# A change to a kernel

A Trainium2 kernel in Tile. Each change is traced through the code before it is run; then its result is given, and at the end why.

## The inputs

From the reference program:

~~~python
D_MODEL = 1024
BATCH = 1
SEQ = 512
DEPTH = 2
DA_HEADS = 4
DA_QK_DIM = 64
DA_V_DIM = 2 * DA_QK_DIM
DA_ROT_DIM = DA_QK_DIM // 4
ROPE_THETA = 500000.0
Q_BLOCK = 128
RET_HEADS = 4
RET_QK_DIM = 32
RET_V_DIM = 2 * RET_QK_DIM
RET_THETA = 10000.0
RET_CHUNK = 128
POOL_GROUPS = 4
POOL_DIM = 64
POOL_WINDOWS = (2, 4, 8, 16)
DA_WIDTH = DA_HEADS * DA_V_DIM
RET_WIDTH = RET_HEADS * RET_V_DIM
POOL_WIDTH = POOL_GROUPS * POOL_DIM
MIX_WIDTH = DA_WIDTH + RET_WIDTH + POOL_WIDTH
SPLIT_SIZES = (DA_HEADS * 2 * DA_QK_DIM, DA_HEADS * 2 * DA_QK_DIM, DA_WIDTH,
               RET_HEADS * RET_QK_DIM, RET_HEADS * RET_QK_DIM, RET_WIDTH, RET_WIDTH,
               POOL_WIDTH)
IN_WIDTH = 2560
D_FF = 2816
CONV_WIDTH = 3
EPS = 1e-6
N_META = 16
GRID_W = 64
GLA_HEADS = 4
GLA_DK = 64
GLA_DV = 128
GLA_KEY = GLA_HEADS * GLA_DK
GLA_VAL = GLA_HEADS * GLA_DV
GLA_RANK = 16
GLA_TAU = 16.0
CHUNK = 64
ATT_HEADS = 8
ATT_KV_HEADS = 2
HEAD_DIM = 64
ATT_Q = ATT_HEADS * HEAD_DIM
def setup_inputs(seed=0):
    out = dict(first_inputs(seed))
    for name, value in second_inputs(seed + 1).items():
        if name != "x":
            out[name + "_2"] = value
    return out
def setup_inputs(seed=0):
    import zlib
    import numpy as np
    out = dict(_drawn_inputs(seed))
    spreads = {}
    factors = {'meta_tokens_2': 3.312,
     'norm_gains_2': 4.562,
     'gla_b2_2': 5.688,
     'gla_gn_2': 8.0,
     'q_norm_2': 8.0,
     'k_norm_2': 8.0,
     'b_merge_2': 8.0,
     'final_norm_2': 2.731}
    for name, (base, spread) in spreads.items():
        noise = np.random.default_rng([zlib.crc32(name.encode()), seed]).standard_normal(out[name].shape)
        drawn = base * np.exp(spread * noise) if base else spread * noise
        out[name] = __import__('jax').numpy.asarray(drawn.astype(out[name].dtype))
    for name, factor in factors.items():
        out[name] = (out[name] * factor).astype(out[name].dtype)
    return out
~~~

## The kernel

This version passes the check below. Parts that the changes do not touch are left out, as marked.

~~~python
import math
from contextlib import ExitStack
import numpy as np
import concourse.bacc as bacc
import concourse.bass as bass
import concourse.tile as tile
from concourse import mybir
from concourse._compat import with_exitstack
from concourse.bass_utils import run_bass_kernel_spmd
F32 = mybir.dt.float32
F32R = mybir.dt.float32r
BF16 = mybir.dt.bfloat16
# ... lines 13 to 15 left out
AX = mybir.AxisListType
PSUM = bass.MemoryType.PSUM
D = 1024
NX = 512
NMETA = 16
T2 = NX + NMETA
NK = 8
DFF = 2816
NF = DFF // 128
L = 2
EPS = 1e-6
LAM_INIT = [0.8 - 0.6 * math.exp(-0.3 * l) for l in range(L)]
V1 = 213
V2 = 48
SW8 = [i + 8 if i < 8 else (i - 8 if i < 16 else i) for i in range(32)]
SW16 = [(i + 16) % 32 for i in range(32)]
NSLOT = 62
FA = (1.5, 0.8), (1.5, 0.8)
FQ = 4.0, 4.0
LAG = 2
PO = ()
PR = 0
NO = 2
NR = 5
FRL = 1.5
FRN = 2.0
VG = 3
RG = 9
# ... lines 44 to 50 stand in the diff
VQ = 1
UO = ((0, 1, 2, 3),) * 3 + ((3, 2, 1, 0),)
FD = (1.3, 1.3, 1.3, 1.3, 1.3, 1.3)
MID = 4
class Net:
    def __init__(self, ctx, tc, d):
        nc = self.nc = tc.nc
        self.tc = tc
        self.d = d
        self.n = 0
        self.xp = ctx.enter_context(tc.tile_pool(name="xp", bufs=1))
        self.cp = ctx.enter_context(tc.tile_pool(name="cp", bufs=1))
        self.sp = ctx.enter_context(tc.tile_pool(name="sp", bufs=NSLOT))
        self.mp = ctx.enter_context(tc.tile_pool(name="mp", bufs=24))
        self.qp = ctx.enter_context(tc.tile_pool(name="qp", bufs=8))
        self.wp = ctx.enter_context(tc.tile_pool(name="wp", bufs=4))
        self.pstack = ctx.enter_context(ExitStack())
        self.block = 0
        self.filler = iter(())
# ... lines 70 to 75 stand in the diff
        self.xt = [self.xp.tile([128, T2], F32, name=f"xt{k}") for k in range(NK)]
        nc.scalar.dma_start(self.v1[:, : 2 * V1], d["vec1"])
        nc.gpsimd.dma_start(self.cst, d["cst"])
        nc.scalar.dma_start(self.v2, d["vec2"])
        self.pre = []
        self.ident = self.cst[:, 0:128]
        self.c1024 = self.cst[:, 128:129]
        self.c128 = self.cst[:, 129:130]
        self.hm64 = self.cst[:, 130:132]
    def begin(self, srcs, T, g):
        nc = self.nc
        ws = [self.wtiles() for _ in srcs]
        c = slice(0, T)
        xs = []
        for k in range(0, NK, 2):
            for i, ((raw, _, _), s) in enumerate(zip(ws, srcs)):
                o = 128 * k % WU
                nc.sync.dma_start(raw[128 * k // WU][:, o : o + 256], s[:, 128 * k : 128 * k + 256])
                if i == 0:
                    nc.sync.dma_start(self.xt[k][:, :NX], self.d["x"][k])
            nc.sync.dma_start(self.xt[k + 1][:, :NX], self.d["x"][k + 1])
        for k in range(NK):
            nc.gpsimd.dma_start(self.xt[k][:, NX:T2], self.d["meta"][k])
        for k in range(0, NK, 2):
            u, c2 = 128 * k // WU, slice(128 * k % WU, 128 * k % WU + 256)
            for w in ws[:1]:
                self.wsplit(*(t[u] for t in w), c2)
            xs.append(self.xsplit(k, g(k), c))
            for w in ws[1:]:
                self.wsplit(*(t[u] for t in w), c2)
            xs.append(self.xsplit(k + 1, g(k + 1), c))
        self.pre = [w[1:] for w in ws]
        for k in range(NK):
            self.sumsq(k, self.xt[k][:, c], c)
        return xs
    def nm(self, s):
        self.n += 1
        return f"{s}_{self.n}"
    def slot(self, name, dt=F32):
# ... lines 115 to 130 left out
    def P(self, name):
        return self.psP.tile([128, 2, 512], F32, tag="P", name=self.nm(name))
    def S(self, name):
        return self.psS.tile([128, 512], F32, tag="S", name=self.nm(name))
# ... lines 135 to 138 left out
    @staticmethod
    def flat(p):
        return p.rearrange("p a b -> p (a b)")[:, 256 : 256 + T2]
    def fill(self, us):
        while us > 0:
            c = next(self.filler, None)
            if c is None:
                return
            us -= c
    def need(self, *keys):
        for k in keys:
            while k not in self.got:
                if next(self.filler, None) is None and k not in self.got:
                    raise KeyError(k)
        r = [self.got.pop(k) for k in keys]
        return r if len(r) > 1 else r[0]
    def drain(self):
        for _ in self.filler:
            pass
    def table(self, f, r):
        self.nc.scalar.activation(self.small("tab")[:1, :1], r[:1, :1], f, scale=0.0)
    def wload(self, src):
        if self.pre:
            return self.pre.pop(0)
        w = []
        for c in range(0, src.shape[-1], WU):
            n = min(WU, src.shape[-1] - c)
            raw, hi, lo = (self.wtile(t) for t in ("raw", "whi", "wlo"))
            self.nc.sync.dma_start(raw[:, :n], src[:, c : c + n])
            self.wsplit(raw, hi, lo, slice(0, n))
            w.append((hi, lo))
        return tuple(zip(*w))
    def wtiles(self):
        return tuple([self.wtile(t) for _ in range(1024 // WU)] for t in ("raw", "whi", "wlo"))
    def wtile(self, n):
        return self.wp.tile([128, WU], F32 if n in ("raw", "sum") else F32R, tag=n, name=self.nm(n), bufs=WB[n])
    @staticmethod
# ... lines 176 to 183 stand in the diff
        h = self.slot(name + "h", F32R)
        l = self.slot(name + "l", F32R)
        nc.scalar.activation(h[:, :T], a, AF.Copy)
        nc.vector.tensor_tensor(out=l[:, :T], in0=a, in1=h[:, :T], op=ALU.subtract)
        return h, l
    def mm(self, *a, **k):
# ... lines 190 to 195 stand in the diff
        whole = T == NX and len(halves) == 2
        for i, (a, b) in enumerate(((wh, xh), (wh, xl), (wl, xh))):
            st, sp = first and i == 0, last and i == 2
            lh = self.wcol(a, wc, M)
            if whole:
                self.mm(ps[:M, :], lhsT=lh, rhs=b[:, :NX], start=st, stop=sp)
                continue
            for h in halves:
                c = slice(0, 256) if h == 0 else slice(256, T)
                if T == NX:
                    o = ps[:M, c]
                else:
                    o = ps[:M, 0, 256:512] if h == 0 else ps[:M, 1, 0 : T - 256]
                self.mm(o, lhsT=lh, rhs=b[:, c], start=st, stop=sp)
    def outs(self, n, T, name="g", tag=None):
        if self.block == 1:
            ps = [(tag or self.A)(name) for _ in range(n)]
            return [(p, p) for p in ps]
        ps = [self.P(name) for _ in range(n)]
        return [(p[:, 0, :], p[:, 0, :]) if T == NX else (p, self.flat(p)) for p in ps]
    def group(self, srcs, xs, T, ps, halves=((0, 1),), r=None):
        ws = [self.wload(c) for c in srcs]
        rb = None
        for hv in halves:
            for k in range(NK):
                for w, o in zip(ws, ps):
                    self.mm3(o[0], w, k * 128, xs[k], T, k == 0, k == NK - 1, halves=hv)
                if r is not None and hv is halves[-1] and k == MID:
                    rb = self.stats2(r, T)
        return rb
    def job(self, key, srcs, xs, T, evac, M=128):
        us = (6 * 0.113 if T == T2 else 3 * 0.216)
        res = []
        for i, src in enumerate(srcs):
            w = self.wload(src)
            p = self.outs(1, T, tag=self.block == 1 and self.F)[0]
            for k in range(NK):
                self.mm3(p[0], w, k * M, xs[k], T, k == 0, k == NK - 1, M)
                yield us
            res.append(evac(i, p[1]))
        self.got[key] = res[0] if len(res) == 1 else res
    def xsplit(self, k, g, c=slice(0, NX), dst=None):
        if g is None:
            return None
        nc = self.nc
        x = self.xt[k][:, c]
        h, l = dst or (self.slot("xh", F32R), self.slot("xl", F32R))
        nc.scalar.activation(h[:, c], x, AF.Copy, scale=g)
        nc.vector.scalar_tensor_tensor(out=l[:, c], in0=x, scalar=g, in1=h[:, c], op0=ALU.mult, op1=ALU.subtract)
        return h, l
    def sumsq(self, k, src, c):
        nc = self.nc
        if k == 0:
            if c.start == 0:
                self.acc = self.slot("acc")
            nc.scalar.activation(self.acc[:, c], src, AF.Square)
        else:
            sq = self.slot("sq")
            nc.scalar.activation(sq[:, c], src, AF.Square)
            nc.vector.tensor_tensor(out=self.acc[:, c], in0=self.acc[:, c], in1=sq[:, c], op=ALU.add)
    def finish(self, k, T, g):
        c = slice(0, T)
        r = self.xsplit(k, g(k), c)
        self.sumsq(k, self.xt[k][:, c], c)
        if self.forms is not None and NK // 2 <= k < NK - 1:
            self.form(k - NK // 2, T, g)
        return r
    def form(self, k, T, g):
        nc = self.nc
        a, b = slice(0, T // 2), slice(T // 2, T)
        x1, x2 = self.xt[k], self.xt[k + NK // 2]
        g1, g2 = g(k), g(k + NK // 2)
        t, u, v = self.slot("tt"), self.slot("tu"), self.slot("tv")
        stt = lambda o, i, s, j: nc.vector.scalar_tensor_tensor(
            out=o, in0=i, scalar=s, in1=j, op0=ALU.mult, op1=ALU.subtract
        )
        nc.scalar.activation(t[:, a], x1[:, a], AF.Copy, scale=g1)
        stt(u[:, a], x1[:, b], g1, t[:, a])
        stt(v[:, a], x2[:, b], g2, u[:, a])
        nc.vector.tensor_tensor(out=u[:, b], in0=v[:, a], in1=t[:, a], op=ALU.subtract)
        stt(v[:, b], x2[:, a], g2, v[:, a])
        self.forms.append((self.split(u[:, :T], "fu"), self.split(v[:, :T], "fv")))
    def compact(self, sq, blocks, col, ps, off=0, stride=1):
# ... lines 279 to 284 left out
    def rsqrt(self, ps, blocks, w, f=None, scale=None):
# ... lines 286 to 288 left out
        m0 = 4 * w
        t = self.small("rs_t")
        if meta:
            nc.gpsimd.memset(t[:, m0:n], 1.0)
        parts = [(128, blocks[0], min(blocks[-1] + 1, 4))] + ([(NMETA, 4, 5)] if meta else [])
        for p, b0, b1 in parts:
            o, i = t[:p, w * b0 : w * b1], ps[:p, w * b0 : w * b1]
            if f is not None:
# ... lines 297 to 300 left out
            if scale is None:
                nc.vector.tensor_scalar(out=o, in0=i, scalar1=EPS, scalar2=None, op0=ALU.add)
            else:
                nc.vector.tensor_scalar(out=o, in0=i, scalar1=scale, scalar2=EPS, op0=ALU.mult, op1=ALU.add)
# ... lines 305 to 309 left out
        nc.vector.tensor_scalar(
            out=y.bitcast(I32), in0=a.bitcast(I32), scalar1=-1, scalar2=0x5F3759DF, op0=ALU.mult, op1=ALU.add
# ... lines 312 to 314 left out
        nc.vector.scalar_tensor_tensor(out=b, in0=a, scalar=-10.0 / 3, in1=a, op0=ALU.add, op1=ALU.mult)
        nc.vector.scalar_tensor_tensor(out=y, in0=b, scalar=5.0, in1=y, op0=ALU.add, op1=ALU.mult)
        nc.vector.scalar_tensor_tensor(out=a, in0=y, scalar=-0.5 * 0.375**3, in1=y, op0=ALU.mult, op1=ALU.mult)
        nc.vector.tensor_tensor(out=a, in0=a, in1=t, op=ALU.mult)
        nc.vector.scalar_tensor_tensor(out=y, in0=a, scalar=1.5 * 0.375, in1=y, op0=ALU.add, op1=ALU.mult)
# ... lines 320 to 333 left out
    def bc_ps(self, T):
        return self.S("bc") if T == NX else self.flat(self.P("bc"))
    def stats(self, T):
        ps = self.S("ssq")
# ... lines 338 to 340 left out
    def stats2(self, r, T):
        rb = self.slot("rbc")
        for bl in (range(4),) if T == NX else (range(4), (4,)):
            bc = self.S("bc")
# ... lines 345 to 347 left out
            self.nc.scalar.copy(rb[:, t0 : t0 + n], bc[:, :n])
        return rb
    def mul_r(self, ps, rb, name):
        T = ps.shape[-1]
        t = self.slot(name)
        self.nc.vector.tensor_tensor(out=t[:, :T], in0=ps, in1=rb[:, :T], op=ALU.mult)
        return t
    def rope(self, t, C, Sn, mask, T, name, pool=None):
# ... lines 356 to 359 left out
        (pool or nc.vector).tensor_tensor(out=o[:, :T], in0=t[:, :T], in1=C[:, :T], op=ALU.mult)
        nc.vector.tensor_tensor(out=s[:, :T], in0=s[:, :T], in1=Sn[:, :T], op=ALU.mult)
        nc.vector.tensor_tensor(out=o[:, :T], in0=o[:, :T], in1=s[:, :T], op=ALU.add)
        return o
    def load(self, name, src, n):
        t = self.slot(name)
        self.nc.gpsimd.dma_start(t[: src.shape[0], :n], src)
# ... lines 367 to 369 left out
    def evac_y(self, m, ps, c, gcol, y=None):
# ... lines 371 to 373 left out
        nc.scalar.activation(y[:, c], ps, AF.Copy, scale=gcol(m))
        return y
    def out1(self, srcs, ks, ins, ys, gcol, next_g, tn):
        nc = self.nc
        m0 = NK - len(srcs)
        ws = [[self.wload(s) for s in src] for src in srcs]
        ps = [[self.A("oh") for _ in srcs] for _ in range(2)]
        H = (slice(0, 256), slice(256, NX))
        rb = self.slot("rbp")
        for hf in range(2):
            c = H[hf]
            bl = (2 * hf, 2 * hf + 1)
            for i in range(len(srcs)):
                for n, (wi, col, k) in enumerate(ks):
                    self.mm3(
                        ps[hf][i], ws[i][wi], col, ins[k], NX, n == 0, n == len(ks) - 1, halves=(hf,)
# ... lines 390 to 392 left out
                self.evac_y(m0 + i, ps[hf][i][:, c], c, gcol, ys[m0 + i])
            pss = self.S("ssy")
            self.compact(self.acc, bl, self.c1024, pss)
            r = self.rsqrt(pss, bl, 1)
            bc = self.S("bcy")
            self.bcast(r, bl, bc)
            nc.scalar.copy(rb[:, c], bc[:, c])
        for hf in range(2):
            c = H[hf]
            cn = slice(256, tn) if hf else c
            if hf == 0:
                xs = []
            for k in range(NK):
                nc.vector.tensor_tensor(out=ys[k][:, c], in0=ys[k][:, c], in1=rb[:, c], op=ALU.mult)
                nc.vector.tensor_tensor(out=self.xt[k][:, c], in0=self.xt[k][:, c], in1=ys[k][:, c], op=ALU.add)
                if hf == 0:
                    xs.append((self.slot("xh", F32R), self.slot("xl", F32R)))
                self.xsplit(k, next_g(k), cn, xs[k])
# ... lines 411 to 413 left out
    def mixer1(self, l, xs):
        nc, d = self.nc, self.d
        wi = d["w_in"]
        T = NX
# ... lines 418 to 430 left out
        ps = self.outs(3, T)
        r = self.stats(NX)
        hv = ((0, 1),) if l == 0 else ((0,), (1,))
        rb = self.group([wi[l, 0], wi[l, 1], wi[l, 4]], xs, T, ps[:3], halves=hv, r=r)
# ... lines 435 to 524 left out
        def pool_half(i, p):
# ... lines 526 to 528 left out
            cur, sh, lo = u, 1, 0
            sums = []
            for _ in range(2 * i + 2):
                lo = lo + sh
# ... lines 533 to 536 left out
                cur, sh = s, sh * 2
# ... lines 538 to 565 left out
        pend = []
# ... lines 567 to 654 left out
        def s1(h, i):
# ... lines 656 to 660 left out
            qb = slice(n - 128, n)
            st = self.small("dst")
            scs = []
            for m in range(2):
                a = slice(64 * m, 64 * m + 64)
# ... lines 666 to 670 left out
                nc.vector.reduce_max(out=st[:, m : m + 1], in_=sc[:, :n], axis=AX.X)
            return st, scs
        def sB(h, i, st, scs):
# ... lines 674 to 677 left out
            p = [self.slot("dp") for _ in range(2)]
            for m in range(2):
                nc.scalar.activation(
                    p[m][:, :n], scs[m][:, :n], AF.Exp, scale=r8[:, i : i + 1], bias=st[:, 2 + m : 3 + m],
# ... lines 682 to 687 left out
            nc.vector.scalar_tensor_tensor(
                out=p[0][:, :n], in0=p[1][:, :n], scalar=st[:, 8:9], in1=p[0][:, :n], op0=ALU.mult, op1=ALU.add
# ... lines 690 to 692 left out
        def s2(h, i, p):
            n = 128 * (i + 1)
            tr = self.S("dtr")
# ... lines 696 to 698 left out
        def sD(h, i, tr):
            n = 128 * (i + 1)
            at = self.slot("dat")
            nc.scalar.copy(at[:, :n], tr[:, :n])
            return at
        od = {}
        def s3(h, i, at):
            if i == UO[h][0]:
                od[h] = self.S("od"), self.small("dss")
            o, ss = od[h]
            c = slice(128 * i, 128 * i + 128)
            for j in range(i + 1):
                nc.tensor.matmul(
                    o[:, c], lhsT=at[:, 128 * j : 128 * j + 128], rhs=vda[j][:, 128 * h : 128 * h + 128],
                    start=j == 0, stop=j == i,
                )
        def s4(h, i):
# ... lines 716 to 721 left out
            for _ in range(2):
                nc.vector.tensor_tensor(out=ss[:, 0:4], in0=ss[:, 0:4], in1=r1, op=ALU.mult)
            rv = self.rsqrt(ss, B4, 1, scale=1.0 / 128)
# ... lines 725 to 731 left out
        def fin2(os):
            tr = self.S("dto")
            for b in B4:
                c = slice(128 * b, 128 * b + 128)
# ... lines 736 to 738 left out
            nc.scalar.activation(h[:, V], tr, AF.Copy, scale=g)
            nc.vector.scalar_tensor_tensor(
                out=l[:, V], in0=tr, scalar=g, in1=h[:, V], op0=ALU.mult, op1=ALU.subtract
# ... lines 742 to 745 left out
        def wo_group(ms, tag):
            p = self.outs(len(ms), T, "wo", tag)
            w = [self.wload(d["w_out"][l, m]) for m in ms]
            wouts[ms] = (p, w)
            for n, k in enumerate(worder[:7]):
                while len(o_da) <= k if k < 4 else k not in mixl:
                    yield 1e9
                src = o_da[k] if k < 4 else mixl[k]
                for j in range(len(ms)):
                    self.mm3(p[j][0], w[j], 128 * k, src, T, n == 0, False)
                    yield 0.65
        def tail_jobs(t):
            yield from t
            yield from wo_group((0, 1), self.F)
# ... lines 760 to 765 left out
        def step(op, n):
            if not 0 <= n < N:
                return
            if op == "A":
                st_[n] = s1(*un[n])
            elif op == "B":
                st_[n] = sB(*un[n], *st_[n])
            elif op == "C":
                st_[n] = s2(*un[n], st_[n])
            elif op == "D":
                st_[n] = sD(*un[n], st_[n])
            elif op == "E":
                s3(*un[n], st_.pop(n))
            elif op == "F":
                f = s4(*un[n])
                if f:
                    q4.append((n, f))
            elif q4 and n >= q4[0][0]:
                fin2(q4.pop(0)[1])
        for n in range(N + 5):
            if n == RG:
                ret_gate()
            for o in ORD.split():
# ... lines 789 to 792 left out
        while q4:
            fin2(q4.pop(0)[1])
        self.fill(1e8)
        for _ in wo_group((2, 3), self.A):
            pass
        ys = []
        gcol = self.c1(l, 8)
        for ms in ((0, 1), (2, 3)):
            p, w = wouts[ms]
            for j, m in enumerate(ms):
                self.mm3(p[j][0], w[j], 128 * 3, o_da[3], T, False, True)
                ys.append(self.evac_y(m, p[j][1], V, gcol))
        mix = o_da + o_ret + o_pool
        p = self.outs(2, T, "wo")
        for j, m in enumerate((4, 5)):
            w = self.wload(d["w_out"][l, m])
            for n, k in enumerate(worder):
                self.mm3(p[j][0], w, 128 * k, mix[k], T, n == 0, n == NK - 1)
# ... lines 811 to 814 left out
    def mlp1(self, l, xs, next_g, tn):
        nc, d = self.nc, self.d
        V = slice(0, NX)
# ... lines 818 to 820 left out
        acts, pend = [], []
        def conv(m):
            cs = []
            for c, u in zip((m, m + NF), pend[m]):
                o = self.slot("cc")
                nc.scalar.activation(o[:, V], u[:, 16:T2], AF.Identity, scale=w2(c), bias=cb(c))
                for s, w in ((15, w1), (14, w0)):
                    nc.vector.scalar_tensor_tensor(
                        out=o[:, V], in0=u[:, s : s + NX], scalar=w(c), in1=o[:, V], op0=ALU.mult, op1=ALU.add
# ... lines 830 to 833 left out
            acts.append(self.split(cs[1][:, V], "ca"))
        self.psum(1)
        for m in range(NF):
            if m == 0:
                p4 = self.outs(4, NX, "up")
                p2 = self.outs(2, NX, "up", self.F)
                r = self.stats(NX)
                src = [up[l, i // 2 + NF * (i % 2)] for i in range(6)]
                self.group(src[:4], xs, NX, p4, halves=((0,), (1,)))
                self.group(src[4:5], xs, NX, p2[:1])
                rb = self.group(src[5:], xs, NX, p2[1:], r=r)
            if m < 3:
                ps = (p4 + p2)[2 * m : 2 * m + 2]
            else:
                ps = self.outs(2, NX, "up")
                for i in range(2):
                    self.group([up[l, m + NF * i]], xs, NX, ps[i : i + 1])
            us = []
            for p in ps:
                u = self.slot("cu")
                nc.gpsimd.memset(u[:, 14:16], 0.0)
                nc.vector.tensor_tensor(out=u[:, 16:T2], in0=p[1], in1=rb[:, V], op=ALU.mult)
                us.append(u)
            pend.append(us)
            if m >= 2:
                conv(m - 2)
        conv(NF - 2)
        conv(NF - 1)
        ys = []
        gcol = self.c1(l, 24)
        srcs = lambda m: d["w_down"][l, m]
        for m in range(NK - 1):
            p = self.outs(1, NX, "dn")[0]
            self.down(srcs(m), acts, NX, p)
            ys.append(self.evac_y(m, p[1], V, gcol))
        return self.out1(
            [[srcs(NK - 1)]], [(0, 128 * k, k) for k in range(NF)], acts, ys, gcol, next_g, tn
        )
    def down(self, src, acts, T, p):
        n = len(acts)
        for k in range(n):
            if 128 * k % WU == 0:
                w = self.wload(src[:, 128 * k : min(128 * k + WU, 128 * n)])
# ... lines 877 to 910 stand in the diff
            for i, (a, b) in enumerate(((0, 0), (0, 1), (1, 0))):
                self.mm(
# ... lines 913 to 957 stand in the diff
            r = self.stats(T)
            for n in (3,) + (1,) * (NR - 3):
                ps = self.outs(n, T, "gu")
                o = len(done)
                last = o + n == NR
                hv = ((0,), (1,)) if n > 1 else ((0, 1),)
                rb = self.group(srcs[o : o + n], xs, T, ps, halves=hv, r=r if last else None)
                for p in ps:
                    if last:
                        done.append(p[1])
                        continue
# ... lines 969 to 1044 stand in the diff
        ps = [self.outs(1, NX, "dn")[0][0] for _ in range(2)]
        m = NK - 1
        for hf in range(2):
            c = slice(256 * hf, 256 * hf + 256)
            bl = (2 * hf, 2 * hf + 1)
            n = len(acts)
            for k in range(n):
                self.mm3(ps[hf], ws, 128 * k, acts[k], NX, k == 0, k == n - 1, halves=(hf,))
            xv = self.xt[m][:, c]
            nc.vector.scalar_tensor_tensor(out=xv, in0=ps[hf][:, c], scalar=0.5, in1=xv, op0=ALU.mult, op1=ALU.add)
            self.sumsq(m, xv, c)
            pss = self.S("ssq")
            self.compact(self.acc, bl, self.c1024, pss)
            bc = self.S("bc")
            self.bcast(self.rsqrt(pss, bl, 1), bl, bc)
            self.finals(out, bc, c)
    def finals(self, out, rb, c):
        nc = self.nc
        for k in range(NK):
            y = self.slot("fy")
            nc.vector.scalar_tensor_tensor(
                out=y[:, c], in0=self.xt[k][:, c], scalar=self.v2[:, 2 * V2 + k : 2 * V2 + k + 1],
                in1=rb[:, c], op0=ALU.mult, op1=ALU.mult,
            )
            (nc.sync if k % 2 else nc.scalar).dma_start(out[k][:, c], y[:, c])
    def mixer2(self, l, xs, next_g):
        nc, d = self.nc, self.d
        last = l == L - 1
        T = T2
        TO = NX if last else T2
        B5 = range(5)
        BO = range(4 if last else 5)
        self.psum(2)
        w2 = d["w_in2"]
        PERM = lambda b: (128, b * 128) if b < 4 else (NMETA, NX)
        ropc = self.load("ropc", d["rope_ax"][0], T)
        rops = self.load("rops", d["rope_ax"][1], T)
        ps = self.outs(2, T)
        r = self.stats(T)
        rb = self.group([w2[l, 0], w2[l, 1]], xs, T, ps, r=r)
# ... lines 1085 to 1094 left out
        def to_tok(t, blocks):
            p = self.P("tt")
# ... lines 1097 to 1101 left out
        va = [self.slot("va") for _ in range(4)]
        vam = self.slot("vam")
        def evac_t(name):
            return lambda i, p: self.mul_r(p, rb, name)
        def evac_raw(i, p):
            t = self.slot("qx")
            nc.scalar.copy(t, p)
            return t
        def evac_lr(i, p):
            lr = self.slot("lr")
            nc.vector.tensor_tensor(out=lr[:32], in0=p[:32], in1=rb[:32], op=ALU.mult)
            nc.gpsimd.memset(lr[32:33, :], 1.0)
            return lr
        def put_v(h, t):
            p = to_tok(t, B5)
            for b in range(4):
                nc.scalar.copy(va[b][:, 128 * h : 128 * h + 128], p[:, 0, 128 * b : 128 * b + 128])
            nc.scalar.copy(vam[:NMETA, 128 * h : 128 * h + 128], p[:NMETA, 1, :128])
        def gate(i, m):
            g = self.need(("g", i, m))
            nc.scalar.activation(g[:, :TO], g[:, :TO], AF.Sigmoid, bias=self.c2(l, 32 + 8 * i)(m))
            return g
        def jobs():
            for j in range(1, 4):
                yield from self.job(("q", j), [w2[l, 2 + j]], xs, T, evac_raw)
            yield from self.job("lr", [d["w_lr"][l]], xs, T, evac_lr, M=32)
            for i in range(2):
                yield from self.job(("qa", i), [w2[l, 6 + i]], xs, T, evac_t("qa"))
                yield from self.job(("ka", i), [w2[l, 8 + i]], xs, T, evac_t("ka"))
            pend = None
            for h in range(4):
                yield from self.job("tva", [w2[l, 10 + h]], xs, T, evac_t("tva"))
                if pend:
                    put_v(*pend)
                    yield 0.6
                pend = (h, self.got.pop("tva"))
            yield from self.job(("r", 0), [w2[l, 14]], xs, TO, evac_t("ra"))
            put_v(*pend)
            self.got["v"] = True
            for h in range(1, 4):
                yield from self.job(("r", h), [w2[l, 14 + h]], xs, TO, evac_t("ra"))
            for i in (1, 0):
                for m in range(NK):
                    yield from self.job(("g", i, m), [w2[l, 18 + 8 * i + m]], xs, TO, evac_t("gg"))
            for m in range(NK):
                p = self.outs(1, TO, "pb")[0]
                w = self.wload(d["w_pab"][l, m][:, 512:])
                for k in range(4):
                    self.mm3(p[0], w, 128 * k, o_b[k], TO, k == 0, k == 3)
                    yield 0.68
# ... lines 1152 to 1155 left out
        def qk_norm(t, name):
            sq = self.slot("qsq")
            nc.scalar.activation(sq, t, AF.Square)
            vs = self.S("qva")
# ... lines 1160 to 1167 left out
        def q_ready(j, t):
# ... lines 1169 to 1173 left out
            if not last:
                bc = self.S("bcm")
# ... lines 1176 to 1178 left out
        tv = self.mul_r(ps[1][1], rb, "tv")
        k_raw = self.slot("kraw")
        nc.scalar.copy(k_raw, ps[0][1])
# ... lines 1182 to 1192 left out
        mq32 = None if last else self.sq128("mq32")
        qx = {0: q_ready(0, self.need(("q", 0)))}
        p = to_tok(tv, B5)
        vb, vbm = self.slot("vb"), self.sq128("vbm")
        nc.scalar.copy(vb[:, :NX], p[:, 0, :])
        nc.scalar.copy(vbm[:NMETA, :], p[:NMETA, 1, :128])
        self.fill(FQ[l])
        kst = []
        for hf in range(2):
            a, o = slice(64 * hf, 64 * hf + 64), slice(64 - 64 * hf, 128 - 64 * hf)
            kh, kl = self.slot("kh", F32R), self.slot("kl", F32R)
            nc.scalar.activation(kh[a], kx[a], AF.Copy)
            nc.vector.tensor_tensor(out=kl[a], in0=kx[a], in1=kh[a], op=ALU.subtract)
            nc.scalar.activation(kh[o], kx[a], AF.Copy)
            nc.scalar.activation(kl[o], kl[a], AF.Copy)
# ... lines 1208 to 1210 left out
        def q_stack(q):
            res = []
            for hf in range(2):
                a, o = slice(64 * hf, 64 * hf + 64), slice(64 - 64 * hf, 128 - 64 * hf)
                s = self.slot("qst", F32R)
                nc.scalar.activation(s[a], q[a], AF.Copy)
                nc.vector.tensor_tensor(out=s[o], in0=q[a], in1=s[a], op=ALU.subtract)
                res.append(s)
            return res
        def s1(sc, terms):
            for jj, kc in ((0, slice(0, 256)), (1, slice(256, T2))):
                o = sc[:, 0, 256:512] if jj == 0 else sc[:, 1, 0 : T2 - 256]
                ops = [(q, kk) for q, hf in terms for kk in kst[hf]]
                for i, (q, kk) in enumerate(ops):
                    nc.tensor.matmul(o, lhsT=q, rhs=kk[:, kc], start=i == 0, stop=i == len(ops) - 1)
        def softmax(sc, scale, nscale):
            st = self.small("st")
            f = self.flat(sc)
            nc.vector.reduce_max(out=st[:, 0:1], in_=f, axis=AX.X)
            nc.vector.tensor_scalar(out=st[:, 1:2], in0=st[:, 0:1], scalar1=nscale, scalar2=None, op0=ALU.mult)
            p = self.slot("pp")
            nc.scalar.activation(p, f, AF.Exp, scale=scale, bias=st[:, 1:2], accum_out=st[:, 2:3])
# ... lines 1233 to 1235 left out
        def s2(sc, p):
            tr = self.S("ptr")
# ... lines 1238 to 1242 left out
            nc.scalar.copy(pt[:, :NX], tr)
            nc.scalar.copy(ptm[:NMETA, :], trm)
            return pt, ptm
        def s3(o, ptp, n=128):
            for b in range(5):
                for hf in range(2):
                    a = slice(64 * hf, 64 * hf + 64)
                    pt, ptm = ptp[hf]
                    c = slice(0, 128) if n == 128 else a
# ... lines 1252 to 1255 left out
        def evac_o(j, o):
            h, lo = self.slot("obh", F32R), self.slot("obl", F32R)
            nc.scalar.activation(h[:, :NX], o, AF.Copy)
            nc.vector.tensor_tensor(out=lo[:, :NX], in0=o, in1=h[:, :NX], op=ALU.subtract)
            o_b.append((h, lo))
# ... lines 1261 to 1266 left out
        for n in range(N + 4):
# ... lines 1268 to 1295 left out
            if 0 <= m < N:
# ... lines 1297 to 1301 left out
                elif u[2] == 1:
                    j, i, _ = u
# ... lines 1304 to 1309 left out
        if not last:
            for j in range(4):
                h, lo = o_b[j]
# ... lines 1313 to 1320 left out
        gt, ab = [], []
# ... lines 1322 to 1331 left out
        for b in B5:
            n, _ = PERM(b)
            nc.scalar.activation(ab[b][:n, :512], ab[b][:n, :512], AF.Exp, scale=-1.0)
        for b in B5:
            n, _ = PERM(b)
# ... lines 1337 to 1346 left out
        qd, kd, sm = {}, {}, {}
# ... lines 1348 to 1481 left out
        def g5(h, s, sm_):
# ... lines 1483 to 1487 left out
            parts = [(p, 0, NX)]
# ... lines 1489 to 1517 left out
        new = []
        for m in range(NK):
# ... lines 1520 to 1527 left out
            xv = self.xt[m][:, :TO]
# ... lines 1529 to 1535 left out
def tile_model(ctx: ExitStack, tc: tile.TileContext, d, out, stages=ALL):
# ... lines 1537 to 1545 left out
    first = stages[0]
# ... lines 1547 to 1553 left out
    xs = net.begin(w0[first[0]](*first[1:]), T0, g_of[first[0]](*first[1:]))
    for i, s in enumerate(stages):
# ... lines 1556 to 1564 left out
        net.next_forms = [] if nx[0] == "f2" else None
# ... lines 1566 to 1573 left out
        else:
            end = nx[0] == "end"
# ... lines 1576 to 1586 left out
def constants():
# ... lines 1588 to 1600 left out
    def table(rot, width, theta, reps):
# ... lines 1602 to 1605 left out
        C = np.ones((width, NX), f)
        S = np.zeros((width, NX), f)
# ... lines 1608 to 1629 left out
    C = np.ones((64, T2), f)
    S = np.zeros((64, T2), f)
# ... lines 1632 to 1736 left out
~~~

## The check

Each version is built for the chip and then run in the instruction-level simulator with its race detector on. The run must end, and the outputs must be finite and agree with the reference within bounds. A version can fail by a data race, a semaphore race, a deadlock, NaN or inf, wrong values, a read of memory that it has not written, or a refusal by the build. The simulator fills memory that was never written with NaN and refuses most reads of bytes that still belong to an earlier tile. Tile gives a tile its slot at its first write; tiles of one tag take their slots in the order in which the code first writes them, while other ready work may be reordered; a deadlock over slots is found when the kernel is built.

## Change 1, to the kernel above

~~~diff
--- before.py
+++ after.py
@@ -44,7 +44,9 @@
 FG = (2.5, 1.0)
 FR = 0.0
 WU = 512
-WB = {"raw": 6, "sum": 3, "whi": 9, "wlo": 9}
+WB = {"raw": 6, "sum": 5, "whi": 8, "wlo": 8}
+LEAD = 6
+USES = {"p1": ("a",), "p2": ("b",), "p6": ("s2",), "p5": ("s1",), "p7": ("s3",), "p4": ("d",), "p3": ("s4",), "g": "ab", "u": "cd"}
 ROUNDS = (8, 16, NF)
 DIRECT = (0, 3, 7, 11, 15, 18, 21)
 ORD = "f A0 B0 C1 D1 f E2 F2 G3"
@@ -70,6 +72,7 @@
         self.got = {}
         self.forms = None
         self.pinned = False
+        self.last = {}
         self.cst = self.cp.tile([128, 144], F32, name="cst")
         self.v2 = self.cp.tile([128, 2 * V2 + 8], F32, name="v2")
         self.v1 = self.slot("v1")
@@ -176,8 +179,9 @@
     def wcol(w, c, n):
         return w[c // WU][:, c % WU : c % WU + n]
     def wsplit(self, raw, hi, lo, c):
-        self.nc.scalar.activation(hi[:, c], raw[:, c], AF.Copy)
-        self.nc.vector.tensor_tensor(out=lo[:, c], in0=raw[:, c], in1=hi[:, c], op=ALU.subtract)
+        h = self.nc.scalar.activation(hi[:, c], raw[:, c], AF.Copy)
+        l = self.nc.vector.tensor_tensor(out=lo[:, c], in0=raw[:, c], in1=hi[:, c], op=ALU.subtract)
+        return h, l
     def split(self, a, name):
         nc = self.nc
         T = a.shape[-1]
@@ -190,6 +194,13 @@
         i = self.nc.tensor.matmul(*a, **k)
         if self.pinned:
             self.tc.keep_in_program_order(i)
+    def queue(self, key, i):
+        if key in self.last:
+            self.tc.add_manual_dep(
+                i.ins, self.last[key], mybir.DependencyInfo(mybir.DependencyClass.NoSync, mybir.DependencyReason.DATA),
+                reason="queue",
+            )
+        self.last[key] = i.ins.name
     def mm3(self, ps, w, wc, xs, T, first, last, M=128, halves=(0, 1)):
         wh, wl = w
         xh, xl = xs
@@ -877,34 +888,30 @@
             self.mm3(p[0], w, 128 * k % WU, acts[k], T, k == 0, k == n - 1)
     def c2(self, l, off):
         return lambda k: self.v2[:, l * V2 + off + k : l * V2 + off + k + 1]
-    def pair(self, gsrc, usrc):
+    def parts_of(self, gsrc, usrc):
         nc = self.nc
-        C = slice(0, WU)
-        raw = []
-        for src in (gsrc, usrc):
-            for h in range(2):
-                raw.append(self.wtile("raw"))
-                nc.sync.dma_start(raw[-1], src[:, WU * h : WU * h + WU])
-        a, b, c, d = raw
-        def parts(t):
+        t = {}
+        def get(n):
+            if n in t:
+                return t[n]
+            if n in "abcd":
+                h = slice(WU * (n in "bd"), WU * (n in "bd") + WU)
+                t[n] = self.wtile("raw")
+                self.queue("raw", nc.sync.dma_start(t[n], (gsrc if n in "ab" else usrc)[:, h]))
+            else:
+                i, j = {"s1": "cd", "s2": ("s1", "a"), "s3": "ac", "s4": ("b", "s2")}[n]
+                i, j = get(i), get(j)
+                t[n] = self.wtile("sum")
+                op = ALU.add if n == "s1" else ALU.subtract
+                self.queue("sum", nc.vector.tensor_tensor(out=t[n], in0=i, in1=j, op=op))
+            return t[n]
+        def parts(n):
             h, l = self.wtile("whi"), self.wtile("wlo")
-            self.wsplit(t, h, l, C)
+            ih, il = self.wsplit(get(n), h, l, slice(0, WU))
+            self.queue("whi", ih)
+            self.queue("wlo", il)
             return h, l
-        def sum_(i, j, op=ALU.subtract):
-            t = self.wtile("sum")
-            nc.vector.tensor_tensor(out=t, in0=i, in1=j, op=op)
-            return t
-        w = {"a": parts(a), "b": parts(b)}
-        s1 = sum_(c, d, ALU.add)
-        s2 = sum_(s1, a)
-        w["s2"] = parts(s2)
-        s3 = sum_(a, c)
-        w["s1"] = parts(s1)
-        s4 = sum_(b, s2)
-        w["s3"] = parts(s3)
-        w["d"] = parts(d)
-        w["s4"] = parts(s4)
-        return w
+        return parts
     def prod(self, o, w, xs, c, first):
         for k in range(NK // 2):
             l = slice(128 * k, 128 * k + 128)
@@ -913,45 +920,98 @@
                     o, lhsT=w[a][:, l], rhs=xs[k][b][:, c], start=first and k == 0 and i == 0,
                     stop=k == NK // 2 - 1 and i == 2, skip_group_check=not first,
                 )
-    def strassen(self, w, xs, T, rb, act):
+    def whole(self, i, xs, T, rb, act):
+        ps = {}
+        def one(o):
+            def go(w):
+                p = self.outs(1, T, "gu")[0]
+                w = tuple(zip(*w))
+                for k in range(NK):
+                    self.mm3(p[0], w, k * 128, xs[k], T, k == 0, k == NK - 1)
+                ps[o] = self.mul_r(p[1], rb, "f" + o)
+                if o == "u":
+                    act(i, ps["g"], ps["u"], False)
+            return go
+        return {"g": one("g"), "u": one("u")}
+    def strassen(self, i, xs, T, rb, act):
         nc = self.nc
         h = T // 2
         a, b = slice(0, h), slice(h, T)
         x1, x2 = xs[: NK // 2], xs[NK // 2 :]
         f1, f2 = zip(*self.forms)
-        pa = self.P("yx")
-        Y, X = pa[:, 0, :h], pa[:, 1, :h]
         s, u = self.slot("fg"), self.slot("fu")
         tt = lambda o, i, j, op: nc.vector.tensor_tensor(out=o, in0=i, in1=j, op=op)
-        self.prod(Y, w["a"], x1, a, True)
-        nc.scalar.copy(s[:, a], Y)
-        self.prod(X, w["b"], x2, a, True)
-        tt(s[:, a], X, s[:, a], ALU.add)
-        yield
-        self.prod(Y, w["s2"], f2, a, False)
-        nc.scalar.copy(s[:, b], Y)
-        yield
-        pz = self.P("z")
-        Z = pz[:, 0, :h]
-        self.prod(Z, w["s1"], f1, a, True)
-        self.prod(Y, w["s3"], f1, b, False)
-        nc.scalar.copy(u[:, b], Y)
-        tt(u[:, b], Z, u[:, b], ALU.add)
-        yield
-        self.prod(Y, w["d"], f2, b, False)
-        tt(u[:, b], u[:, b], rb[:, b], ALU.mult)
-        tt(u[:, a], Y, rb[:, a], ALU.mult)
-        yield
-        self.prod(Z, w["s4"], x2, b, False)
-        tt(s[:, b], Z, s[:, b], ALU.add)
-        act(s, u, True)
-        yield
+        ps = {}
+        def p1(w):
+            Y = ps["Y"] = self.P("y")[:, 0, :h]
+            self.prod(Y, w[0], x1, a, True)
+            nc.scalar.copy(s[:, a], Y)
+        def p2(w):
+            X = self.S("x")[:, :h]
+            self.prod(X, w[0], x2, a, True)
+            tt(s[:, a], X, s[:, a], ALU.add)
+        def p6(w):
+            self.prod(ps["Y"], w[0], f2, a, False)
+            nc.scalar.copy(s[:, b], ps["Y"])
+        def p5(w):
+            Z = ps["Z"] = self.P("z")[:, 0, :h]
+            self.prod(Z, w[0], f1, a, True)
+        def p7(w):
+            self.prod(ps["Y"], w[0], f1, b, False)
+            nc.scalar.copy(u[:, b], ps["Y"])
+            tt(u[:, b], ps["Z"], u[:, b], ALU.add)
+        def p4(w):
+            self.prod(ps["Y"], w[0], f2, b, False)
+            tt(u[:, b], u[:, b], rb[:, b], ALU.mult)
+            tt(u[:, a], ps["Y"], rb[:, a], ALU.mult)
+        def p3(w):
+            self.prod(ps["Z"], w[0], x2, b, False)
+            tt(s[:, b], ps["Z"], s[:, b], ALU.add)
+            act(i, s, u, True)
+        return {"p1": p1, "p2": p2, "p6": p6, "p5": p5, "p7": p7, "p4": p4, "p3": p3}
+    @staticmethod
+    def product_order(kinds):
+        LAT = 24
+        need = {"p6": ("p1",), "p5": ("p1",), "p7": ("p6", "p5"), "p4": ("p7",), "p3": ("p7",), "p2": ("p1",)}
+        takes, frees = {"p1", "p5", "g", "u"}, {"p4", "p3", "g", "u"}
+        left = [(m, o) for m, kd in enumerate(kinds) for o in (("p1", "p2", "p6", "p5", "p7", "p4", "p3") if kd == "7" else ("g", "u"))]
+        end, out, t = {}, [], 0
+        hold = []
+        while left:
+            first = left[0][0]
+            best = None
+            for m, o in left:
+                if m > first + 1:
+                    break
+                at = max([t] + [end[m, d] + (0 if (d, o) in (("p1", "p2"), ("p1", "p5"), ("p5", "p7")) else LAT) for d in need.get(o, ()) if (m, d) in end])
+                if any((m, d) not in end for d in need.get(o, ())):
+                    continue
+                if o in takes:
+                    busy = [f for f in hold if f is None or f > t]
+                    if len(busy) >= 3:
+                        if None in busy and sum(f is None for f in busy) >= 3:
+                            continue
+                        at = max(at, sorted(f for f in busy if f is not None)[len(busy) - 3])
+                if best is None or at < best[0]:
+                    best = (at, m, o)
+            at, m, o = best
+            t = at + (48 if o in ("g", "u") else 12)
+            end[m, o] = t
+            left.remove((m, o))
+            if o in takes:
+                hold = [f for f in hold if f is None or f > at]
+                hold.append(t + LAT if o in ("g", "u") else None)
+            elif o in frees:
+                hold.remove(None)
+                hold.append(t + LAT)
+            out.append((m, o))
+        return out
     def ffn2(self, l, f, xs, g, next_g, out=None):
         nc, d = self.nc, self.d
         T = NX if (l, f) == (L - 1, 1) else T2
         self.psum(2)
         gw, uw, dw = d["ffn_g"][l, f], d["ffn_u"][l, f], d["ffn_d"][l, f]
-        acts = []
+        acts = {}
         srcs = [w for m in range(NF) for w in (gw[m], uw[m])]
         done = []
         if (l, f) == (0, 0):
@@ -969,76 +1029,68 @@
                     t = self.slot("gur")
                     nc.scalar.copy(t[:, :T], p[1])
                     done.append(t[:, :T])
-        def act(s, u, scale):
+        def act(i, s, u, scale):
             if scale:
                 nc.vector.tensor_tensor(out=s[:, :T], in0=s[:, :T], in1=rb[:, :T], op=ALU.mult)
             nc.scalar.activation(s[:, :T], s[:, :T], AF.Silu)
             nc.vector.tensor_tensor(out=s[:, :T], in0=s[:, :T], in1=u[:, :T], op=ALU.mult)
-            acts.append(self.split(s[:, :T], "fa"))
-        pend = iter(())
+            acts[i] = self.split(s[:, :T], "fa")
         new = []
-        seven = lambda m: m < NF and not (m in DIRECT or done[2 * m : 2 * m + 2])
-        wp = {}
-        def ahead(m):
-            if m not in wp and seven(m):
-                wp[m] = self.pair(srcs[2 * m], srcs[2 * m + 1])
+        seven = lambda m: not (m in DIRECT or done[2 * m : 2 * m + 2])
         def forms():
             for k in range(len(self.forms), NK // 2):
                 self.form(k, T, g)
         if done:
             forms()
-        for m in range(NF):
-            ahead(m)
-            self.pinned = m > 0
-            if seven(m):
-                if seven(m + 1) and m + 1 not in ROUNDS:
-                    ahead(m + 1)
-                cur = self.strassen(wp.pop(m), xs, T, rb, act)
-                next(cur)
-                next(pend, None)
-                next(cur)
-                next(pend, None)
-                next(cur)
-                pend = cur
-            else:
+        m0 = 0
+        for m1 in ROUNDS:
+            ms = list(range(m0, m1))
+            for m in ms[: 1 if not m0 and not done else (NR + 1) // 2 if not m0 else 0]:
                 ps = done[2 * m : 2 * m + 2]
-                o = 2 * m + len(ps)
-                if m == 0 and not ps:
+                if not ps:
                     ps = self.outs(2, T, "gu")
                     r = self.stats(T)
                     rb = self.group(srcs[:2], xs, T, ps, r=r)
                     forms()
                     ps = [p[1] for p in ps]
-                for i in range(o, 2 * m + 2):
-                    if len(ps) == 2:
-                        break
+                elif len(ps) == 1:
                     p = self.outs(1, T, "gu")
-                    self.group([srcs[i]], xs, T, p)
-                    ps.append(p[0][1])
-                    for _ in pend:
-                        pass
-                act(self.mul_r(ps[0], rb, "fg"), self.mul_r(ps[1], rb, "fu"), False)
-            if m + 1 in ROUNDS:
-                for _ in pend:
-                    pass
-                o = m + 1 - len(acts)
-                fin = m == NF - 1
+                    self.group([srcs[2 * m + 1]], xs, T, p)
+                    ps = ps + [p[0][1]]
+                act(m, self.mul_r(ps[0], rb, "fg"), self.mul_r(ps[1], rb, "fu"), False)
+                ms = ms[1:]
+            self.pinned = True
+            get, w, do = {}, {}, {}
+            order = self.product_order(["7" if seven(m) else "2" for m in ms])
+            for n in range(len(order) + LEAD):
+                if n < len(order):
+                    i, o = order[n]
+                    if i not in get:
+                        get[i] = self.parts_of(srcs[2 * ms[i]], srcs[2 * ms[i] + 1])
+                    w[i, o] = [get[i](p) for p in USES[o]]
+                if n >= LEAD:
+                    i, o = order[n - LEAD]
+                    m = ms[i]
+                    if i not in do:
+                        f = self.strassen if seven(m) else self.whole
+                        do[i] = f(m - m0, xs, T, rb, act)
+                    do[i][o](w.pop((i, o)))
+            self.pinned = False
+            fin = m1 == NF
+            if fin:
+                self.forms = self.next_forms
+            dsrc = lambda i: dw[i][:, 128 * m0 : 128 * m1]
+            for i in range(NK - 1 if fin and out is not None else NK):
+                p = self.outs(1, T, "dn")[0]
+                self.down(dsrc(i), acts, T, p)
+                xv = self.xt[i][:, :T]
+                nc.vector.scalar_tensor_tensor(out=xv, in0=p[1], scalar=0.5, in1=xv, op0=ALU.mult, op1=ALU.add)
                 if fin:
-                    self.forms = self.next_forms
-                dsrc = lambda i: dw[i][:, 128 * o : 128 * m + 128]
-                for i in range(NK - 1 if fin and out is not None else NK):
-                    p = self.outs(1, T, "dn")[0]
-                    self.down(dsrc(i), acts, T, p)
-                    xv = self.xt[i][:, :T]
-                    nc.vector.scalar_tensor_tensor(
-                        out=xv, in0=p[1], scalar=0.5, in1=xv, op0=ALU.mult, op1=ALU.add
-                    )
-                    if fin:
-                        new.append(self.finish(i, T, next_g))
-                if fin and out is not None:
-                    self.ending(out, self.wload(dsrc(NK - 1)), acts)
-                acts.clear()
-        self.pinned = False
+                    new.append(self.finish(i, T, next_g))
+            if fin and out is not None:
+                self.ending(out, self.wload(dsrc(NK - 1)), acts)
+            acts.clear()
+            m0 = m1
         return new
     def ending(self, out, ws, acts):
         nc = self.nc
~~~

### Trace

1. The diff, hunk by hunk.
- `WB`: sum 3 to 5, whi and wlo 9 to 8. `LEAD = 6` and `USES` are new.
- `self.last = {}` is new. `wsplit` returns its two instructions. `queue` adds NoSync edges for raw, sum, whi and wlo.
- `pair` becomes `parts_of`, which makes raws, sums and splits on demand.
- `strassen` becomes seven closures: Y and Z in tag P, X in tag S. `whole` does direct g/u products.
- `product_order` computes a static order. `ffn2` runs by rounds, with `acts` a dict.

2. Space. Old tiles of [128, 512] 4-byte data: 6+3+9+9 = 27. New: 6+5+8+8 = 27. There is no growth.

3. Operands and algebra. `n in "abcd"` picks gsrc for a, b and usrc for c, d; `n in "bd"` takes columns 512:1024. That matches the old raw list. s1 = c+d, s2 = s1-a, s3 = a-c and s4 = b-s2, as removed. Product inputs also match: Y gets a·x1a, s2·f2a, s3·f1b, d·f2b; X gets b·x2a; Z gets s1·f1a, s4·x2b. Each split is (h, l), so `w[0]` is what `prod` indexes. `whole` turns [(h0,l0),(h1,l1)] into ((h0,h1),(l0,l1)), the form `wcol` indexes.

4. Does the emitted order respect the data? `need` for p3 lists only p7, yet p3 calls `act(i, s, u, True)`, which also reads what p2, p6 and p4 wrote. The scheduler has to be run.
Kinds for round one without `done` are m=1..7: 7,7,2,7,7,7,2 (indices 0..6). p1_0 runs at 0, p2_0 at 12. p6_0 would be at 36 and p5_0 at 24, so p5_0. Then p6_0 at 36, p1_1 at 48, p2_1 at 60, p7_0 at 72, p6_1 at 84 (p5_1 is refused, three None held), p4_0 at 108, p3_0 at 120, p5_1 at 144, p7_1 at 156, g2 at 168, p4_1 at 216, p3_1 at 228, u2 at 240.
From 288: p1_3 p2_3 p5_3 p6_3 p1_4 p2_4 p7_3 p6_4 p4_3 p3_3 p5_4 p7_4 p1_5 p2_5 p4_4 p3_4 p6_5 p5_5 g6 p7_5 u6 p4_5 p3_5.
p4 and p3 have the same `at` formula, neither takes a tile, p4 stands first in `left`, and `at < best[0]` is strict, so p4 always precedes p3. p2 has an earlier bound than p3 and also stands before it. g precedes u by the same tie rule. The missing entries never bite.

5. Can `best` be None? With three None held among two pairs, such as y0, z0, y1, p7_0/p4_0/p3_0 remain allowed. If y0, y1, z1 were held, the second pair could finish and free one. `hold.remove(None)` always finds one, because the filter keeps None.

6. Raw slots (6). Could a later product hold a raw that an earlier one needs? Walk: p1_0 a0; p2_0 b0; p5_0 c0, d0; p1_1 a1; p2_1 b1: six live. p7_0 makes s3_0, the last reader of a0 and c0, leaving b0 d0 a1 b1. p6_1 then takes c1 and d1: six exactly. p4_0 frees d0 and p3_0 frees b0. p7_1 frees a1 and c1 before g2 takes two (b1 d1 a2 b2). The 3,4 pair repeats six. At g6: a5 b5 c5 d5 a6 b6 is six; a6 and b6 need only their splits, so u6 can follow. It fits.

7. Sum slots (5). At p6_1: s2_0, s1_1, s2_1, plus s3_0 until its split, is four. At p3_0: s2_0, s1_1, s2_1, s4_0 is four, or five if s3_0 is still there. It fits.

8. Other rounds. Round two is 7,7,7,2 twice: after p3_0 comes p5_1 p7_1 p1_2 p2_2 p4_1 p3_1 p6_2 p5_2 g3 p7_2 u3 p4_2 p3_2, the tail already walked. Round three is 7,7,2 twice, the head already walked. The `done` case is 2,7,7,7,2: g and u first, then the same tail. No new maximum appears.

9. whi/wlo at 8 with seven products in flight, and g/u using two each: is that 14 needed at once? Splits are written in product order and matmuls consume them in that same pinned order. A waiting split blocks no earlier matmul, and one product needs at most two. The lead merely shortens.
Outside ffn2: `group(src[:4]...)` in mlp1 holds four loads of 1024 columns, 8 tiles, and fits exactly. mixer1 holds `wo_group((0, 1))` and `wo_group((2, 3))`, at most 4+4 = 8; the closing products of both stand in code before the loads of m=4,5. `out1` in mlp1 loads 2816 columns, 6 tiles. The ninth tile is not needed in the printed code; some of mixer1 and mixer2 is left out.

10. PSUM. Code order holds at most three live P tiles (y0, z0, y1; then y1, z1, g2), matching the three that `outs(3, T, "gu")` already takes. X is one S bank with at most 264 columns, freed by its add. P's exact count is left out. Y and Z each start once; the later `first=False` products add where has_written is set. The Trainium skill (PSUM) allows synchronised reads mid-group, and no other start enters those banks. X no longer shares Y's tile, so no bank is shared.

11. `queue` edges. Each key stays on one engine: raw on sync, sum and wlo on vector, whi on scalar. Each edge points from a new instruction to an earlier one in code, the same direction as slot order. No cycle is formed. The edges carry no data guarantee; tile accesses supply the semaphores.

12. sp slots: xs 16, forms 16, acts 16, rb and v1 2, s/u for two units 4: 54, with a few temporaries, below 62. The previous code also kept two units open.

13. Names. `f` is reassigned after its last use as an index. `acts[i]` uses m-m0 and is filled for 0..len-1 before `down`. `dsrc` slices 128*m0:128*m1, equal to the old range. In the (0,0) case m=2 has one done entry and loads `srcs[5]`, which is right. `forms()` runs before the first `zip(*self.forms)`.

14. Weighing. No fault was found. The riskiest spot is the raw ring, full at p6_1, closed by `"p7": ("s3",)` standing before p6_1 in the order and freeing a0 and c0. Next is the whi count of exactly 8 outside ffn2. Left-out mixer lines and the builder's handling of the manual edges remain as residual risk. The forecast is a pass.

Verdict before the run: it passes the check (chance of passing: 82 in 100).

### Result

The version passed the check.

## Why change 1 passed

A near version deadlocked:

~~~text
DeadlockException: Deadlock detected!
Tile sum_2692_12397 (needed by I-12398, InstTensorTensor from kernel.py::906) is waiting for a slot of tag 'sum' of pool 'wp' (bufs=3); all of that tag's slots are held by sum_2661_12206, sum_2684_12358, sum_2685_12360.
Tile raw_2707_12476 (needed by I-12477, InstDMACopy from kernel.py::900) is waiting for a slot of tag 'raw' of pool 'wp' (bufs=6); all of that tag's slots are held by raw_2653_12190, raw_2664_12212, raw_2669_12269, raw_2682_12354, raw_2683_12356, raw_2695_12416.
If the tiles on a line above must be live at the same time, raise bufs= for their tag or give some of them another tag.
  line 1783, in kernel: with tile.TileContext(nc) as tc:
~~~

From that version to this one:

~~~diff
--- before.py
+++ after.py
@@ -45,5 +45,5 @@
 FR = 0.0
 WU = 512
-WB = {"raw": 6, "sum": 3, "whi": 9, "wlo": 9}
+WB = {"raw": 6, "sum": 5, "whi": 8, "wlo": 8}
 LEAD = 6
 USES = {"p1": ("a",), "p2": ("b",), "p6": ("s2",), "p5": ("s1",), "p7": ("s3",), "p4": ("d",), "p3": ("s4",), "g": "ab", "u": "cd"}
@@ -973,5 +973,5 @@
     def product_order(kinds):
         LAT = 24
-        need = {"p6": ("p1",), "p5": ("p1",), "p7": ("p6", "p5"), "p4": ("p7",), "p3": ("p7",), "p2": (), "p1": ()}
+        need = {"p6": ("p1",), "p5": ("p1",), "p7": ("p6", "p5"), "p4": ("p7",), "p3": ("p7",), "p2": ("p1",)}
         takes, frees = {"p1", "p5", "g", "u"}, {"p4", "p3", "g", "u"}
         left = [(m, o) for m, kd in enumerate(kinds) for o in (("p1", "p2", "p6", "p5", "p7", "p4", "p3") if kd == "7" else ("g", "u"))]
@@ -984,5 +984,5 @@
                 if m > first + 1:
                     break
-                at = max([t] + [end[m, d] + (0 if (d, o) in (("p1", "p5"), ("p5", "p7")) else LAT) for d in need.get(o, ()) if (m, d) in end])
+                at = max([t] + [end[m, d] + (0 if (d, o) in (("p1", "p2"), ("p1", "p5"), ("p5", "p7")) else LAT) for d in need.get(o, ()) if (m, d) in end])
                 if any((m, d) not in end for d in need.get(o, ())):
                     continue
~~~

The deciding place is the `sum` tag. Recounted from `product_order`, the start of each run of sevens goes p1_0, p2_0, p5_0, p6_0, p1_1, p2_1, p7_0, p6_1, p4_0, p3_0. p6_1 makes s1_1 and s2_1 while s2_0 must stay for `"s4": ("b", "s2")`. At p3_0 the new s4_0 is a fourth live sum. s1_1 is released only by its split in p5_1, and `self.queue("whi", ih)` keeps that split behind the split of s4_0. s2_1 waits for s4_1. Four slots are therefore needed, five while s3_0 lingers, and `"sum": 5` supplies them.

The near version had `"sum": 3`. Its message fits: sum_2692 waits while sum_2661, sum_2684 and sum_2685 hold every slot. The name counter fits s4_0 waiting on s2_0, s1_1 and s2_1: raw_2682 and raw_2683 are c1 and d1, made just before s1_1 and s2_1, and the six names between sum_2685 and sum_2692 are the `x` tile, the d split's two, the `z` tile and the s4 split's two. The raw_2707 wait is likely a consequence, since b0 (likely raw_2653) is freed only by the s4_0 subtraction.

The deciding rule comes from the message and the check's text: tiles that must live together need that many slots, and the build finds the cycle. The two added slots are paid for by whi and wlo going from 9 to 8 each: 27 tiles before and after. The repair also makes p2 need p1. By a recount with the near version's `need`, that leaves the order up to this s4_0 as it was and only moves the p2 of a third seven later, so it is not what gives s4_0 its slot.

The trace in hindsight. The forecast was right. Step 7 decided it: its counts of four sums at p6_1 and "four, or five" at p3_0 recount correctly, above the near version's 3 and within 5. The schedule times in step 4, the six raws in step 6, the 27 tiles in step 2 and the 54 slots in step 12 also recount. Step 14 ranked the raw ring above the sums; the near run failed first for want of a sum slot. Step 9 on the mixers and step 10 on the P count rest partly on left-out lines. The pass settles the doubts over 8 whi/wlo slots and over the manual edges for this build; it settles nothing about the chip.

To carry over. When a static order interleaves two units that share a tile tag, walk the emitted order and count tiles from first write to last access, adding readers held back by queue edges or by the slot order of another tag. Compare the peak with that tag's `bufs`.
